# A change to a kernel

A Trainium2 kernel in Tile. Each change is traced through the code before it is run; then its result is given, and at the end why.

## The inputs

From the reference program:

~~~python
D_MODEL = 1024
BATCH = 1
SEQ = 1024
DEPTH = 1
D_SSM = 384
SSM_GROUP = 16
N_SSM_GROUPS = D_SSM // SSM_GROUP
SSM_STATE = 64
POOL_WINDOWS = (2, 4, 8, 16)
N_POOL_GROUPS = len(POOL_WINDOWS)
POOL_GROUP = 64
D_POOL = N_POOL_GROUPS * POOL_GROUP
MAX_WINDOW = max(POOL_WINDOWS)
SGU_HEADS = 6
SGU_HEAD_DIM = 64
D_SGU = SGU_HEADS * SGU_HEAD_DIM
CHUNK = 128
D_MIX = D_SSM + D_POOL + D_SGU
D_IN = D_SSM + D_POOL + 2 * D_SGU
D_FF = ((8 * D_MODEL // 3 + 255) // 256) * 256
EPS = 1e-6
kernel_name = "hybrid_s5_pool_sgu_trunk"
_first_inputs = setup_inputs
_narrow_inputs = setup_inputs
~~~

The reference program's inputs, by name, type and shape:

~~~text
x: float32 [1, 1024, 1024]
g_mix: float32 [1, 1024]
w_in: float32 [1, 1024, 1408]
A_re: float32 [1, 24, 64]
A_im: float32 [1, 24, 64]
log_dt: float32 [1, 24]
B_re: float32 [1, 24, 64, 16]
B_im: float32 [1, 24, 64, 16]
C_re: float32 [1, 24, 16, 64]
C_im: float32 [1, 24, 16, 64]
D_skip: float32 [1, 384]
w_glu: float32 [1, 384, 384]
b_glu: float32 [1, 384]
w_pool: float32 [1, 4, 64, 64]
pool_scale: float32 [1, 256]
sgu_ln_g: float32 [1, 384]
sgu_ln_b: float32 [1, 384]
w_spatial: float32 [1, 6, 128, 128]
b_spatial: float32 [1, 6, 128]
w_out: float32 [1, 1024, 1024]
g_ffn: float32 [1, 1024]
w_gate: float32 [1, 1024, 2816]
w_up: float32 [1, 1024, 2816]
w_down: float32 [1, 2816, 1024]
g_final: float32 [1024]
~~~

## The kernel

This version passes the check below. Parts that the changes do not touch are left out, as marked.

~~~python
import math
from contextlib import ExitStack
from itertools import zip_longest
import numpy as np
import concourse.bass as bass
import concourse.tile as tile
from concourse import mybir
from concourse._compat import with_exitstack
F32 = mybir.dt.float32
F32R = mybir.dt.float32r
I32 = mybir.dt.int32
AF = mybir.ActivationFunctionType
ALU = mybir.AluOpType
PSUM = bass.MemoryType.PSUM
P = 128
D = 1024
NT = 1024
KD = D // P
DFF = 2816
NF = DFF // P
D_SSM = 384
G = 24
CH = 16
NS = 64
L = 8
EPS = 1e-6
WINDOWS = (2, 4, 8, 16)
NCW, NCR, NCC, NDO, NDR = (int(v) for v in '0,1,6,9,24'.split(","))
N4, N5, NSB, NWO = (int(v) for v in '11,9,4,6'.split(","))
SEQ = '0v1woBu2uuup'
SEQ2 = 'aVYqYYAGb'
KA = [int(c) for c in '567']
KB = [k for k in (3, 4, 0, 1, 2, 5, 6, 7) if k not in KA]
ENG = dict(e.split(":") for e in 'sq:00111011,wq:001,tc:101,ts:010,m1:101,m2:001,ps:01010,vl:100,ln:0,wl:01111110,wo:01111111,vq:000,vv:111,vs:000,t1:0000,t2:0110,T2:0010,T3:0010,T4:0000,gs:1111,fl:0001,cq:0,pw:1,gz:0001,rs:0000,dg:0,am:00,fg:1001,fa:0011'.split(","))
NVT = 2
NWARM = 11
NTAIL = 4
@with_exitstack
def trunk(ctx: ExitStack, tc: tile.TileContext, A, O):
    nc = tc.nc
    V, S, GP, PE, SY = nc.vector, nc.scalar, nc.gpsimd, nc.tensor, nc.sync
    mult, add, sub = ALU.mult, ALU.add, ALU.subtract
    def en(key, i=0, default="0"):
        v = ENG.get(key, default)
        return GP if v[i % len(v)] == "1" else V
    const = ctx.enter_context(tc.tile_pool(name="const", bufs=1))
    dram = ctx.enter_context(tc.tile_pool(name="dram", bufs=1, space=bass.MemoryType.DRAM))
    sc4, scK, scR = ExitStack(), ExitStack(), ExitStack()
    kst = scK.enter_context(tc.tile_pool(name="kst", bufs=1, side="right"))
    bigp = sc4.enter_context(tc.tile_pool(name="bigp", bufs=1))
    s4 = sc4.enter_context(tc.tile_pool(name="s4", bufs=N4))
    s5 = sc4.enter_context(tc.tile_pool(name="s5", bufs=N5))
    x1d = dram.tile([P, 8, 2, 512], F32, name="x1d")
    actd = dram.tile([NF // 2, 7, P, 512], F32, name="actd")
    td = dram.tile([NF // 2, 4, P, 512], F32, name="td")
    def slot(shape, dt, name):
        return s4.tile(shape, dt, tag="s4", name=name)
    def slot5(shape, dt, name):
        return s5.tile(shape, dt, tag="s5", name=name)
    ident = const.tile([P, P], F32, tag="ident", name="ident")
    ones = const.tile([P, P], F32, tag="ones", name="ones")
    pcol = const.tile([P, 32], F32, tag="pcol", name="pcol")
    ssm = kst.tile([P, 3, G], F32, tag="ssm", name="ssm")
    S.dma_start(pcol, A["pcol"])
    GP.memset(ones, 1.0)
    warm = const.tile([P, 1], F32, tag="warm", name="warm")
    S.activation(warm, ones[:, 0:1], AF.Square)
    g_mix, pscale, b_glu, bsp = pcol[:, 0:8], pcol[:, 8:10], pcol[:, 10:13], pcol[:, 13:19]
    winv, sgn, nsgn = pcol[:, 19:21], pcol[:, 21:22], pcol[:, 22:23]
    def rsqrt(dst, src, shape, pool, eng):
        bits = pool.tile(shape, I32, tag="rs_i", name="rs_i", bufs=2)
        t = pool.tile(shape, F32, tag="rs_t", name="rs_t", bufs=2)
        vh = pool.tile(shape, F32, tag="rs_v", name="rs_v", bufs=2)
        V.tensor_scalar(bits, src.bitcast(I32), -0.5, float(0x5F3759DF), mult, add)
        eng.tensor_scalar(vh, src, -0.5, None, mult)
        y = bits.bitcast(F32)
        for it in range(3):
            eng.tensor_tensor(t, y, y, mult)
            eng.tensor_tensor(t, t, vh, mult)
            o = dst if it == 2 else y
            eng.scalar_tensor_tensor(o, t, 1.5, y, add, mult)
    def inv_rms(dst, ss, pool, rest=None, e=V):
        bits = pool.tile([P, 1], I32, tag="ir_i", name="ir_i", bufs=3)
        t = pool.tile([P, 1], F32, tag="ir_t", name="ir_t", bufs=3)
        vh = pool.tile([P, 1], F32, tag="ir_v", name="ir_v", bufs=3)
# ... lines 86 to 95 left out
    def sm(name, dt=F32):
        return kst.tile([P, G], dt, tag="sm_" + name, name="sm_" + name)
# ... lines 98 to 115 left out
    def sincos(sn, cs, th, e):
        k, r, z, h, m, n, t, u = (sm(x) for x in ("sk", "sr", "sz", "sh", "smm", "snn", "st", "su"))
        RND = 12582912.0
# ... lines 119 to 150 left out
    pw = kst.tile([P, 2, 9, G], F32, tag="pw", name="pw")
    pw_r, pw_i = pw[:, 0], pw[:, 1]
    pw_is = kst.tile([P, 8, G], F32, tag="pw_is", name="pw_is")
    mag8 = sm("mag8")
    f_re, f_ims = sm("fre"), sm("fims")
    ecs = kst.tile([P, 8, 2, G], F32, tag="ecs", name="ecs")
    ec, es = ecs[:, :, 0], ecs[:, :, 1]
    def ssm_params():
        e = V
        dt, mag, th = sm("dt"), sm("mag"), sm("th")
        cs, sn = ecs[:, 7, 0], ecs[:, 7, 1]
        t, u, den = sm("t1"), sm("t2"), sm("den")
        exp_(dt, ldt, e)
        e.tensor_tensor(th, a_im, dt, mult)
        e.tensor_tensor(mag, a_re, dt, mult)
        exp_(mag, mag, e)
        sincos(sn, cs, th, e)
        e.memset(pw_r[:, 0], 1.0)
        e.memset(pw_i[:, 0], 0.0)
        ar, ai = pw_r[:, 1], pw_i[:, 1]
        e.tensor_tensor(ar, mag, cs, mult)
        e.tensor_tensor(ai, mag, sn, mult)
        e.tensor_tensor(den, a_re, a_re, mult)
        e.tensor_tensor(t, a_im, a_im, mult)
        e.tensor_tensor(den, den, t, add)
        V.reciprocal(den, den)
        e.scalar_tensor_tensor(t, ar, -1.0, a_re, add, mult)
        e.tensor_tensor(u, ai, a_im, mult)
        e.tensor_tensor(t, t, u, add)
        e.tensor_tensor(f_re, t, den, mult)
        e.tensor_tensor(u, ai, a_re, mult)
        e.scalar_tensor_tensor(t, ar, -1.0, a_im, add, mult)
        e.tensor_tensor(u, u, t, sub)
        e.tensor_tensor(u, u, den, mult)
        e.tensor_scalar(f_ims, u, sgn, None, mult)
        e = en('pw')
        t4, u4 = (kst.tile([P, 2, 4, G], F32, tag="pt_" + x, name="pt_" + x) for x in "tu")
        for m in (1, 2, 4):
            br, bi = (z[:, m:m + 1, :].unsqueeze(1).to_broadcast([P, 2, m, G]) for z in (pw_r, pw_i))
            src = pw[:, :, 1:m + 1]
            e.tensor_tensor(t4[:, :, :m], src, br, mult)
            e.tensor_tensor(u4[:, :, :m], src, bi, mult)
            e.tensor_tensor(pw_r[:, m + 1:2 * m + 1], t4[:, 0, :m], u4[:, 1, :m], sub)
            e.tensor_tensor(pw_i[:, m + 1:2 * m + 1], t4[:, 1, :m], u4[:, 0, :m], add)
        e.tensor_scalar(pw_is, pw_i[:, 0:8], sgn, None, mult)
        e = en('cq')
        e.tensor_tensor(mag, mag, mag, mult)
        e.tensor_tensor(mag, mag, mag, mult)
        e.tensor_tensor(mag8, mag, mag, mult)
        csquare(e, ecs[:, 7], ecs[:, 7])
        csquare(e, ecs[:, 7], ecs[:, 7])
        csquare(e, ecs[:, 7], ecs[:, 0])
        for q in range(6):
            csquare(e, ecs[:, q], ecs[:, q + 1])
    def csquare(e, z, o):
        sq, d = (kst.tile([P, 2, G], F32, tag="q_" + x, name="q_" + x) for x in "sd")
        n = sm("q_n")
        e.tensor_tensor(sq, z, z, mult)
        if e is V:
            e.scalar_tensor_tensor(d[:, 1], z[:, 0], 2.0, z[:, 1], mult, mult)
        else:
            e.tensor_tensor(d[:, 1], z[:, 0], z[:, 1], mult)
            e.tensor_scalar(d[:, 1], d[:, 1], 2.0, None, mult)
        e.tensor_tensor(d[:, 0], sq[:, 0], sq[:, 1], sub)
        e.tensor_tensor(n, sq[:, 0], sq[:, 1], add)
        e.tensor_scalar(n, n, -1.0, 2.0, mult, add)
        e.tensor_tensor(o, d, n.unsqueeze(1).to_broadcast([P, 2, G]), mult)
    G8 = 8
    def state_in(i):
        wp, wq = slot5([P, G8, L, CH], F32, f"wp{i}"), slot5([P, G8, L, CH], F32, f"wq{i}")
        w = slot5([P, G8, P], F32, f"wt{i}")
        gs = slice(i * G8, (i + 1) * G8)
        def bb(t):
            return t[:, gs].unsqueeze(2).to_broadcast([P, G8, L, CH])
        def bw(t):
            return t[:, 0:8, gs].rearrange("p t g -> p g t").unsqueeze(3).to_broadcast([P, G8, L, CH])
        V.tensor_tensor(wp, bb(bq[:, 0]), bw(pw_r), mult)
        en('wq', i).tensor_tensor(wq, bb(bq[:, 1]), bw(pw_is), mult)
        V.tensor_tensor(wp, wp, wq, add)
        for q in range(2):
            pw = py(f"wtr{i}{q}")
            for g in range(4):
                PE.transpose(pw[:, g * P:(g + 1) * P], wp[:, q * 4 + g].rearrange("p s c -> p (s c)"), ident)
            S.copy(w[:, q * 4:q * 4 + 4], pw.rearrange("p (g m) -> p g m", g=4))
        return w
    def tables(i):
        c, s = slot5([P, G8, P], F32, f"tabc{i}"), slot5([P, G8, P], F32, f"tabs{i}")
        tb = slot5([P, 2, G8, 64], F32, f"tbt{i}")
        tmp, tmp2 = tb[:, 0], tb[:, 1]
        gs = slice(i * G8, (i + 1) * G8)
        GP.memset(c[:, :, 0:1], 1.0)
        GP.memset(s[:, :, 0:1], 0.0)
        for q in range(7):
            m = 1 << q
            bc = ec[:, q, gs].unsqueeze(2).to_broadcast([P, G8, m])
            bs = es[:, q, gs].unsqueeze(2).to_broadcast([P, G8, m])
            o = slice(m, 2 * m)
            e, f = en('tc', i), en('ts', i, '1')
            e.tensor_tensor(c[:, :, o], c[:, :, 0:m], bc, mult)
            e.tensor_tensor(tmp[:, :, 0:m], s[:, :, 0:m], bs, mult)
# ... lines 251 to 256 left out
    xhl = [bigp.tile([P, 2, KD // 2, NT], F32R, tag=f"big{i}", name=f"xhl{i}") for i in range(2)]
    def xs(hl, k, c):
        return xhl[k // 4][:, hl, k % 4, c]
    psA = ExitStack()
    ps = psA.enter_context(tc.tile_pool(name="ps", bufs=1, space=PSUM))
    def pm(name, shape=(P, 512)):
        return ps.tile(list(shape), F32, tag="pm", name=name, bufs=4)
    def py(name, shape=(P, 512)):
        return ps.tile(list(shape), F32, tag="py", name=name, bufs=2)
    def px(name, shape=(P, 512)):
        return ps.tile(list(shape), F32, tag="px", name=name, bufs=2)
    scA = ExitStack()
    scV, scO = ExitStack(), ExitStack()
    pv = scV.enter_context(tc.tile_pool(name="pv", bufs=1))
    pa = scA.enter_context(tc.tile_pool(name="pa", bufs=1, side="right"))
    def mm3(out, lh, ll, rh, rl, start, stop):
        PE.matmul(out, lh, rh, start=start, stop=False)
        PE.matmul(out, lh, rl, start=False, stop=False)
        PE.matmul(out, ll, rh, start=False, stop=stop)
    def load_w(k, c0, n, e, eh=S):
        raw = pa.tile([P, 384], F32, tag="wraw", name=f"wraw{c0}_{k}", bufs=3)
        SY.dma_start(raw[:, :n], A["w_in"][k * P:(k + 1) * P, c0:c0 + n])
        w = pa.tile([P, 2, 384], F32R, tag="w3", name=f"w{c0}_{k}", bufs=8)
        (S.copy if eh is S else eh.tensor_copy)(w[:, 0, :n], raw[:, :n])
        e.tensor_tensor(w[:, 1, :n], raw[:, :n], w[:, 0, :n], sub)
        return w
    wm = py("warm")
    for i in range(NWARM):
        PE.matmul(wm[:, 0:P], ones, ones, start=True, stop=True)
    zap = [(pm if i < 4 else px)(f"za{i}") for i in range(6)]
    sqs = slot([P, NT], F32, "sqs")
    par = slot5([P, 2, G, CH], F32, "parB")
    btmp = slot5([P, 2, G, CH], F32, "btmp")
    for k in range(KD):
        xr = slot([P, NT], F32, f"xr{k}")
        halves = [slice(0, 512), slice(512, NT)] if k == 0 else [slice(0, NT)]
        for q, c in enumerate(halves):
            (S if q else SY).dma_start(xr[:, c], A["xT"][:, k, c])
        w = load_w(k, 0, 384, V, V if k == 0 else S)
        if k == 0:
            S.dma_start(ssm, A["ssm"])
            S.dma_start(ident, A["ident"])
            S.dma_start(par, A["sB"][:, 0:2])
        for c in halves:
            S.activation(xs(0, k, c), xr[:, c], AF.Copy, scale=g_mix[:, k:k + 1])
        for c in halves:
            V.scalar_tensor_tensor(xs(1, k, c), xr[:, c], g_mix[:, k:k + 1], xs(0, k, c), mult, sub)
        if k == 0:
            S.activation(sqs, xr, AF.Square)
        else:
            sq = slot5([P, NT], F32, f"sq{k}")
            S.activation(sq, xr, AF.Square)
            en('sq', k, '1').tensor_tensor(sqs, sqs, sq, add)
        for m in range(3):
            for h in range(2):
                ms, hs = slice(m * P, (m + 1) * P), slice(h * 512, (h + 1) * 512)
                mm3(zap[m * 2 + h], w[:, 0, ms], w[:, 1, ms], xs(0, k, hs), xs(1, k, hs), k == 0, k == KD - 1)
    with tc.high_priority():
        pq = py("ssq", (P, 8))
        for n in range(8):
            PE.matmul(pq[:, n:n + 1], sqs[:, n * P:(n + 1) * P], ones[:, 0:1], start=True, stop=True)
        rstd = kst.tile([P, 8], F32, tag="rstd", name="rstd")
        msq = kst.tile([P, 8], F32, tag="msq", name="msq")
        V.tensor_scalar(msq, pq, 1.0 / D, EPS, mult, add)
        rsqrt(rstd, msq, [P, 8], const, V)
        dg = slot([P, 8, P], F32, "dg")
        V.tensor_tensor(dg, ident.unsqueeze(1).to_broadcast([P, 8, P]), rstd.unsqueeze(2).to_broadcast([P, 8, P]), mult)
        rsb = slot([P, NT], F32, "rsb")
        for hb in range(2):
            pr = py(f"rsb{hb}")
            for n in range(4):
                PE.matmul(pr[:, n * P:(n + 1) * P], ones, dg[:, hb * 4 + n], start=True, stop=True)
            S.copy(rsb[:, hb * 512:(hb + 1) * 512], pr)
    zdram = dram.tile([D_SSM, 8, P], F32, name="zdram")
    zf = [slot([P, 8, P], F32, f"zf{m}") for m in range(3)]
    for m in range(3):
        for h in range(2):
            hs = slice(h * 512, (h + 1) * 512)
            o = zf[m].rearrange("p s j -> p j s")[:, h * 64:(h + 1) * 64]
            V.tensor_tensor(o, zap[m * 2 + h].rearrange("p (j s) -> p j s", s=8), rsb[:, hs].rearrange("p (j s) -> p j s", s=8), mult)
        SY.dma_start(zdram[m * P:(m + 1) * P], zf[m])
    ssm_params()
    bq = kst.tile([P, 2, G, CH], F32, tag="bq", name="bq")
    def bcc(a):
        return a.unsqueeze(2).to_broadcast([P, G, CH])
    e = V
    e.tensor_tensor(bq[:, 0], par[:, 0], bcc(f_re), mult)
    e.tensor_tensor(btmp[:, 0], par[:, 1], bcc(f_ims), mult)
    e.tensor_tensor(bq[:, 0], bq[:, 0], btmp[:, 0], add)
    e.tensor_tensor(bq[:, 1], par[:, 1], bcc(f_re), mult)
    e.tensor_tensor(btmp[:, 1], par[:, 0], bcc(f_ims), mult)
    e.tensor_tensor(bq[:, 1], bq[:, 1], btmp[:, 1], sub)
    def load_u(i, slot5=slot5):
        u = slot5([P, G8, P], F32, f"u{i}")
        for s in range(8):
            src = zdram[i * P:(i + 1) * P, s].rearrange("(g c) j -> c g j", c=CH)
            (SY if s % 2 else S).dma_start(u[(7 - s) * CH:(8 - s) * CH], src)
        return u
    wsr = slot([P, 6, P], F32, "wsr")
    msk = pa.tile([P, P], F32, tag="msk", name="msk")
    S.dma_start(msk, A["mask"])
    S.dma_start(wsr, A["wsT"])
    wsh, wsl = slot([P, 6, P], F32R, "wsh"), slot([P, 6, P], F32R, "wsl")
    GP.tensor_tensor(wsr, wsr, msk.unsqueeze(1).to_broadcast([P, 6, P]), mult)
    S.copy(wsh, wsr)
    GP.tensor_tensor(wsl, wsr, wsh, sub)
    def swap(dst, src):
        SY.dma_start(dst[0:64], src[64:128])
        S.dma_start(dst[64:128], src[0:64])
    def scan_block(i):
# ... lines 367 to 369 left out
        h = slot5([P, G8, P], F32, f"h{i}")
        hs = slot5([P, G8, P], F32, f"hs{i}")
        GP.memset(h[:, :, 0:1], 0.0)
        for q in range(2):
            pxx = py(f"x{i}{q}")
            for g in range(4):
                gl = q * 4 + g
                PE.matmul(pxx[:, g * P:(g + 1) * P], w[:, gl], u[:, gl], start=True, stop=True)
            S.copy(h[:, q * 4:q * 4 + 4, 1:], pxx.rearrange("p (g m) -> p g m", g=4)[:, :, 0:P - 1])
        swap(hs, h)
        V.tensor_tensor(h, h, tc_, mult)
        en('m1', i).tensor_tensor(hs, hs, ts_, mult)
        V.tensor_tensor(h, h, hs, add)
        for g in range(G8):
            gg = i * G8 + g
            V.tensor_tensor_scan(h[:, g], mag8[:, gg:gg + 1].to_broadcast([P, P]), h[:, g], 0.0, mult, add)
        swap(hs, h)
        V.tensor_tensor(h, h, tc_, mult)
        en('m2', i).tensor_tensor(hs, hs, ts_, mult)
        V.tensor_tensor(h, h, hs, sub)
        return h
    hs_, yT, ub = {}, {}, []
    def yt(k, h):
        if (k, h) not in yT:
            yT[k, h] = slot([P, 2, 512], F32R, f"yT{k}_{h}")
        return yT[k, h]
    def z_b():
        wb = [load_w(k, 384, 256, en('wl', k, '1')) for k in range(KD)]
        for m in range(2):
            ub.append(slot([P, NT], F32, f"ub{m}"))
            for h in range(2):
                pz = pm(f"zb{m}{h}")
                for k in range(KD):
                    ms, hs = slice(m * P, (m + 1) * P), slice(h * 512, (h + 1) * 512)
                    mm3(pz, wb[k][:, 0, ms], wb[k][:, 1, ms], xs(0, k, hs), xs(1, k, hs), k == 0, k == KD - 1)
                V.tensor_tensor(ub[m][:, hs], pz, rsb[:, hs], mult)
    wpr = pa.tile([P, 2, P], F32, tag="wpr", name="wpr")
    wph = kst.tile([P, 2, 2, P], F32R, tag="wph", name="wph")
    pinv = kst.tile([P, 2, 16], F32, tag="pinv", name="pinv")
    S.dma_start(wpr, A["wpool"])
    S.dma_start(pinv, A["pinv"])
    S.copy(wph[:, 0], wpr)
    GP.tensor_tensor(wph[:, 1], wpr, wph[:, 0], sub)
    def shifted_sum(e, dst, src, d, p0):
        e.tensor_tensor(dst[p0:, d:], src[p0:, d:], src[p0:, 0:NT - d], add)
        V.tensor_copy(dst[p0:, 0:d], src[p0:, 0:d])
    def pool_mix(m):
        w1, w2 = slot([P, NT], F32, f"pw1_{m}"), slot([P, NT], F32, f"pw2_{m}")
        shifted_sum(en('ps', 0), w1, ub[m], 1, 0)
        if m == 0:
            shifted_sum(en('ps', 1), w2, w1, 2, 64)
        else:
            shifted_sum(en('ps', 2), w2, w1, 2, 0)
            shifted_sum(en('ps', 3), w1, w2, 4, 0)
            shifted_sum(en('ps', 4), w2, w1, 8, 64)
        for p, w in ((slice(0, 64), w1), (slice(64, P), w2)):
            V.tensor_tensor(w[p, 0:16], w[p, 0:16], pinv[p, m], mult)
            V.scalar_tensor_tensor(w2[p], w[p], winv[p, m:m + 1], ub[m][p], mult, sub)
        for h in range(2):
            hs = slice(h * 512, (h + 1) * 512)
            phl = slot([P, 2, 512], F32R, f"phl{m}{h}")
            S.copy(phl[:, 0], w2[:, hs])
            GP.tensor_tensor(phl[:, 1], w2[:, hs], phl[:, 0], sub)
            pz = px(f"pl{m}{h}")
            mm3(pz, wph[:, 0, m], wph[:, 1, m], phl[:, 0], phl[:, 1], True, True)
            y = yt(3 + m, h)
            S.mul(y[:, 0], pz, pscale[:, m:m + 1])
            V.scalar_tensor_tensor(y[:, 1], pz, pscale[:, m:m + 1], y[:, 0], mult, sub)
    lngb = pv.tile([P, 2, 384], F32, tag="lngb", name="lngb")
    S.dma_start(lngb, A["lngb"])
    st6 = kst.tile([P, 8, 6], F32, tag="st6", name="st6")
    mv = kst.tile([P, 8, 2], F32, tag="mv", name="mv")
    lrs = kst.tile([P, 8], F32, tag="lrs", name="lrs")
    wv, wu, mx = [], [], []
    def z_v(b):
        if not wv:
            wv.extend(load_w(k, 1024, 384, en('wl', k, '1')) for k in range(KD))
        bs = slice(4 * b, 4 * b + 4)
        vt = pv.tile([P, 4, 384], F32, tag="vt", name=f"vt{b}", bufs=NVT)
        for n in range(4 * b, 4 * b + 4):
            pz = pm(f"zv{n}")
            c = slice(n * P, (n + 1) * P)
            for k in range(KD):
                mm3(pz[:, 0:384], xs(0, k, c), xs(1, k, c), wv[k][:, 0], wv[k][:, 1], k == 0, k == KD - 1)
            v = vt[:, n % 4]
            S.activation(v, pz[:, 0:384], AF.Gelu_apprx_tanh, scale=rstd[:, n:n + 1])
            V.bn_stats(st6[:, n], v)
            V.bn_aggr(mv[:, n], st6[:, n])
        V.tensor_scalar(lrs[:, bs], mv[:, bs, 1], EPS, None, add)
        rsqrt(lrs[:, bs], lrs[:, bs], [P, 4], const, V)
        for n in range(4 * b, 4 * b + 4):
            v = vt[:, n % 4]
            V.scalar_tensor_tensor(v, v, mv[:, n, 0:1], lngb[:, 0], sub, mult)
            V.scalar_tensor_tensor(v, v, lrs[:, n:n + 1], lngb[:, 1], mult, add)
        vhl = [slot([P, 2, 4, P], F32R, f"vhl{b}{i}") for i in range(3)]
        for i in range(3):
            v = vt[:, :, i * P:(i + 1) * P]
            S.copy(vhl[i][:, 0], v)
            en('vl', i).tensor_tensor(vhl[i][:, 1], v, vhl[i][:, 0], sub)
        if not mx:
            mx.extend(slot([P, 8, P], F32, f"mx{i}") for i in range(3))
        for h in range(6):
            pz = px(f"sp{h}{b}")
            c = slice((h % 2) * 64, (h % 2) * 64 + 64)
            mm3(pz[:, 0:256], wsh[:, h], wsl[:, h], vhl[h // 2][:, 0, :, c], vhl[h // 2][:, 1, :, c], True, True)
            S.activation(mx[h // 2][:, bs, c], pz[:, 0:256].rearrange("p (n d) -> p n d", n=4), AF.Identity, bias=bsp[:, h:h + 1])
    def z_u(n):
        if not wu:
            wu.extend(load_w(k, 640, 384, en('wl', k, '1')) for k in range(KD))
        pz = pm(f"zu{n}")
        c = slice(n * P, (n + 1) * P)
        for k in range(KD):
            mm3(pz[:, 0:384], xs(0, k, c), xs(1, k, c), wu[k][:, 0], wu[k][:, 1], k == 0, k == KD - 1)
        gu = pa.tile([P, 384], F32, tag="gu", name=f"gu{n}", bufs=2)
        S.activation(gu, pz[:, 0:384], AF.Gelu_apprx_tanh, scale=rstd[:, n:n + 1])
        pt = px(f"yc{n}", (P, 384))
        for i in range(3):
            V.tensor_tensor(gu[:, i * P:(i + 1) * P], gu[:, i * P:(i + 1) * P], mx[i][:, n], mult)
            PE.transpose(pt[:, i * P:(i + 1) * P], gu[:, i * P:(i + 1) * P], ident)
        h, c = n // 4, slice((n % 4) * P, (n % 4) * P + P)
        for i in range(3):
            y = yt(5 + i, h)
            S.copy(y[:, 0, c], pt[:, i * P:(i + 1) * P])
            V.tensor_tensor(y[:, 1, c], pt[:, i * P:(i + 1) * P], y[:, 0, c], sub)
    nwo = nwt = 0
    def wo_tile(name):
        nonlocal nwt
        nwt += 1
        return (po if (nwt - 1) % 6 < 3 else pb).tile([P, 2, 512], F32R, tag="wo", name=name, bufs=3)
    def load_wo(k, h):
        nonlocal nwo
        nwo += 1
        if nwo <= 3:
            raw = slot5([P, 2, 512], F32, f"oraw{k}_{h}")[:, 0]
        else:
            raw = pb.tile([P, 512], F32, tag="oraw", name=f"oraw{k}_{h}", bufs=2)
        SY.dma_start(raw, A["w_out"][k * P:(k + 1) * P, h * 512:(h + 1) * 512])
        w = wo_tile(f"wo{k}_{h}")
        S.copy(w[:, 0], raw)
        en('wo', k).tensor_tensor(w[:, 1], raw, w[:, 0], sub)
        return w
    un = 0
    for st in SEQ:
# ... lines 513 to 516 left out
        elif st in "vw":
            z_v("vw".index(st))
            if st == "w":
                scV.close()
                po = scO.enter_context(tc.tile_pool(name="po", bufs=1, reuse_waits="tile"))
# ... lines 522 to 531 left out
    pb = scB.enter_context(tc.tile_pool(name="pb", bufs=1, reuse_waits="tile"))
    sb = scB.enter_context(tc.tile_pool(name="sb", bufs=NSB, reuse_waits="tile"))
    def slotb(shape, dt, name):
        return sb.tile(shape, dt, tag="sb", name=name)
    x1 = {}
    def x1v(n, h):
        return x1[n][:, h]
    def out_tile(ks, w, h, n, first):
        pz = pm(f"wo{h}{n}{int(first)}")
        c = slice((n % 4) * P, (n % 4) * P + P)
        for q, k in enumerate(ks):
            y = yt(k, n // 4)
            mm3(pz, y[:, 0, c], y[:, 1, c], w[k][:, 0], w[k][:, 1], q == 0, q == len(ks) - 1)
        V.tensor_tensor(x1v(n, h), pz, x1v(n, h), add)
    def out_part_a(ks, h):
        w = {k: load_wo(k, h) for k in ks} if h else wa0
        for n in range(8):
            if h == 0:
                x1[n] = slot5([P, 2, 512], F32, f"x1_{n}")
                SY.dma_start(x1[n], A["xtok"][:, n].rearrange("p (h d) -> p h d", h=2))
            out_tile(ks, w, h, n, True)
    def out_part_b(ks, after):
        if 2 * len(ks) <= NWO:
            w = [{k: load_wo(k, h) for k in ks} for h in range(2)]
            for n in range(8):
                for h in range(2):
                    out_tile(ks, w[h], h, n, False)
                after(n)
        else:
            for h in range(2):
                w = {k: load_wo(k, h) for k in ks}
                for n in range(8):
                    out_tile(ks, w, h, n, False)
                    if h:
                        after(n)
# ... lines 567 to 570 left out
    bigS = bigp.tile([P, 8192], F32, tag="big0", name="bigS")
    vv = bigS[:, 0:3456].rearrange("p (g t c) -> p g t c", g=G, t=9)
    tt = bigS[:, 3456:6528].rearrange("p (g m) -> p g m", g=G)
    vq = bigS[:, 6528:6528 + 1152].rearrange("p (g t c) -> p g t c", g=G8, t=9)
    kall = bigS[0:CH, 6528:6528 + 1536].rearrange("p (g m) -> p g m", g=G // 2)
    def s5_weights():
        GP.tensor_scalar(parc[:, 0], parc[:, 0], sgn, -1.0, mult, mult)
        for i in range(3):
            gs = slice(i * G8, (i + 1) * G8)
            def bc(t):
                return t[:, gs].unsqueeze(2).to_broadcast([P, G8, 9, CH])
            def bw(t):
                return t[:, :, gs].rearrange("p t g -> p g t").unsqueeze(3).to_broadcast([P, G8, 9, CH])
            en('vv', i, '1').tensor_tensor(vv[:, gs], bc(parc[:, 0]), bw(pw_r), mult)
            en('vq', i).tensor_tensor(vq, bc(parc[:, 1]), bw(pw_i), mult)
            en('vs', i).tensor_tensor(vv[:, gs], vv[:, gs], vq, sub)
        GP.memset(tt, 0.0)
        GP.tensor_tensor(dsk, dsk, ident[0:CH, 0:CH].unsqueeze(1).to_broadcast([CH, G, CH]), mult)
        for hf in range(2):
            for q in range(3):
                pk = py(f"k{hf}{q}")
                for g in range(4):
                    gg = hf * 12 + q * 4 + g
                    PE.matmul(pk[0:CH, g * P:(g + 1) * P], bq[:, 0, gg], vv[:, gg, 0:8].rearrange("p t c -> p (t c)"), start=True, stop=True)
                S.copy(kall[:, q * 4:q * 4 + 4], pk[0:CH].rearrange("p (g m) -> p g m", g=4))
            GP.tensor_tensor(kall[:, :, 0:CH], kall[:, :, 0:CH], dsk[:, hf * 12:hf * 12 + 12], add)
            for s in range(8):
                (SY if s % 2 else S).dma_start(tt[(7 - s) * CH:(8 - s) * CH, hf * 12:hf * 12 + 12, s * CH:], kall[:, :, 0:P - s * CH])
    gT = bigp.tile([P, 3, 2, NT], F32R, tag="big1", name="gT")
    def s5_out(i):
        u = load_u(i, slotb)
        yg = slotb([P, 8, P], F32, f"yg{i}")
        for q in range(2):
            pyy = py(f"y{i}{q}")
            for g in range(4):
                g8 = q * 4 + g
                gg = i * G8 + g8
                o = pyy[:, g * P:(g + 1) * P]
                PE.matmul(o, u[:, g8], tt[:, gg], start=True, stop=False)
                PE.matmul(o, hs_[i][:, g8], vv[:, gg, 1:9].rearrange("p t c -> p (t c)"), start=False, stop=True)
            ov = yg.rearrange("p s (g c) -> p g s c", c=CH)[:, q * 4:q * 4 + 4]
            S.activation(ov, pyy.rearrange("p (g s c) -> p g s c", g=4, s=8), AF.Gelu_apprx_tanh)
        for q in range(2):
            pt = px(f"gt{i}{q}")
            for s in range(4):
                PE.transpose(pt[:, s * P:(s + 1) * P], yg[:, q * 4 + s], ident)
            pv = pt.rearrange("p (s j) -> p s j", s=4)
            hv = gT[:, i, 0].rearrange("p (j s) -> p s j", s=8)[:, q * 4:q * 4 + 4]
            lv = gT[:, i, 1].rearrange("p (j s) -> p s j", s=8)[:, q * 4:q * 4 + 4]
            S.copy(hv, pv)
            V.tensor_tensor(lv, pv, hv, sub)
    def glu():
        wg = []
        for k in range(3):
            raw = pb.tile([P, 512], F32, tag="oraw", name=f"graw{k}", bufs=2)
            SY.dma_start(raw[:, 0:384], A["w_glu"][k * P:(k + 1) * P])
            w = wo_tile(f"wg{k}")
            S.copy(w[:, 0, 0:384], raw[:, 0:384])
            V.tensor_tensor(w[:, 1, 0:384], raw[:, 0:384], w[:, 0, 0:384], sub)
            wg.append(w)
        for h in range(2):
            hs = slice(h * 512, (h + 1) * 512)
            for m in range(3):
                pz = px(f"glu{h}{m}")
                ms = slice(m * P, (m + 1) * P)
                for k in range(3):
                    mm3(pz, wg[k][:, 0, ms], wg[k][:, 1, ms], gT[:, k, 0, hs], gT[:, k, 1, hs], k == 0, k == 2)
                t = slotb([P, 2, 512], F32, f"glt{h}{m}")
                S.activation(t[:, 0], pz, AF.Sigmoid, bias=b_glu[:, m:m + 1])
                GP.tensor_tensor(t[:, 1], gT[:, m, 0, hs], gT[:, m, 1, hs], add)
                V.tensor_tensor(t[:, 0], t[:, 0], t[:, 1], mult)
                y = yt(m, h)
                S.copy(y[:, 0], t[:, 0])
                V.tensor_tensor(y[:, 1], t[:, 0], y[:, 0], sub)
    wd = A["w_down"].rearrange("(p q r) c -> p q r c", q=2, r=P)
    a, b = slice(0, 512), slice(512, 1024)
    def behind(first, *later):
        for i in later:
            tc.add_manual_dep(i.ins, first.ins.name, mybir.DependencyInfo(mybir.DependencyClass.NoSync, mybir.DependencyReason.DATA), reason="order")
    class Rights:
        def __init__(o, k):
            o.p, h = divmod(k, 2)
            o.c, o.n = slice(h * 256, h * 256 + 256), f"{o.p}{h}"
        def load(o, first):
            o.r = [tr.tile([P, 2, 256], F32, tag=f"t{q}", name=f"t{q}_{o.n}") for q in range(2)]
            o.x = tr.tile([P, 256], F32, tag="x", name=f"tx_{o.n}")
            for q, r in enumerate(o.r):
                i = SY.dma_start(r, wd[o.p, q].rearrange("r (q c) -> r q c", q=2)[:, :, o.c])
                if first is not None:
                    behind(first, i)
        def sums(o, first):
            r0, r1 = o.r
            behind(first, V.tensor_tensor(o.x, r0[:, 1], r1[:, 1], add))
            behind(first, V.tensor_tensor(r0[:, 1], r0[:, 1], r0[:, 0], add))
            V.tensor_tensor(r1[:, 1], r1[:, 1], r0[:, 1], add)
            V.tensor_tensor(r1[:, 0], r1[:, 0], r1[:, 1], add)
        def store(o, first):
            r0, r1 = o.r
            for d, t in ((td[o.p, 2, :, o.c], o.x), (td[o.p, 3, :, o.c], r0[:, 1]), (td[o.p, 0:2, :, o.c].rearrange("q r c -> r q c"), r1)):
                i = SY.dma_start(d, t)
                if first is not None:
                    behind(first, i)
    yi = 0
    for st in SEQ2:
# ... lines 675 to 682 left out
            pool_mix("pq".index(st))
        elif st == "G":
            glu()
    bb = [bigp.tile([P, 2, 4, NT], F32R, tag=f"big{1 - i}", name=f"bb{i}") for i in range(2)]
    vec = const
    def ffn_norm(n):
        ffn_norm_(n)
        if n == E0:
            g0.load()
        if n == E1:
            g0.prep("A1")
    def ffn_norm_(n):
        if n == 0:
            gffn.append(slot([P, 2, 512], F32, "gffn"))
            S.dma_start(gffn[0], A["g_ffn"])
        hn = slotb([P, 2, 512], F32, f"hn{n}")
        S.activation(hn, x1[n], AF.Square, accum_out=ssf[:, n:n + 1])
        S.dma_start(x1d[:, n], x1[n])
        GP.tensor_tensor(hn, x1[n], gffn[0], mult)
        pv = []
        for h in range(2):
            pt = (py if h else px)(f"h2t{n}{h}")
            for q in range(4):
                PE.transpose(pt[:, q * P:(q + 1) * P], hn[:, h, q * P:(q + 1) * P], ident)
            pv.append(pt.rearrange("p (k t) -> p k t", k=4))
        c = slice(n * P, (n + 1) * P)
        if n < 4:
            for h in range(2):
                S.copy(bb[h][:, 0, :, c], pv[h])
                V.tensor_tensor(bb[h][:, 1, :, c], pv[h], bb[h][:, 0, :, c], sub)
            return
        if n == 4:
            t2r.extend(slot5([P, 2, 512], F32, f"t2r{q}") for q in range(2))
        m = slice((n - 4) * P, (n - 3) * P)
        t1 = slotb([P, 2, 512], F32, f"t1{n}")[:, 0].rearrange("p (k t) -> p k t", k=4)
        V.tensor_tensor(t1, pv[0], bb[0][:, 0, :, m], sub)
        en('t1', n).tensor_tensor(t1, t1, bb[0][:, 1, :, m], sub)
        S.copy(bb[1][:, 0, :, c], pv[1])
        V.tensor_tensor(bb[1][:, 1, :, c], pv[1], bb[1][:, 0, :, c], sub)
        for q in range(2):
            V.tensor_tensor(t2r[q][:, :, m], pv[1][:, 2 * q:2 * q + 2], t1[:, 2 * q:2 * q + 2], sub)
        S.copy(bb[0][:, 0, :, c], t1)
        en('t2', n).tensor_tensor(bb[0][:, 1, :, c], t1, bb[0][:, 0, :, c], sub)
    t2r, gffn = [], []
    ssf = const.tile([P, 8], F32, tag="ssf", name="ssf")
    scK.close()
    crx = scR.enter_context(tc.tile_pool(name="crx", bufs=4, side="right", reuse_waits="tile"))
    def split(src, n, name):
        hi, lo = (slot5([P, NT], F32R, x + name)[:, 0:n] for x in "hl")
        S.copy(hi, src)
        V.tensor_tensor(lo, src, hi, sub)
        return hi, lo
    class Half:
        def __init__(o, p, j):
            o.p, o.j, o.P, o.w = p, j, {}, {}
            o.n = f"{p}{j}"
        def load(o):
            o.r = [crx.tile([P, NT], F32, tag="r", name=f"r{q}{o.n}") for q in range(2)]
            for q in (1, 0):
                o.ld = SY.dma_start(o.r[q], A["w_gu"][2 * o.p + q, :, o.j])
            r2 = o.r[1]
            o.add(r2[:, 0:512], r2[:, 512:])
        def add(o, dst, src):
            GP.dma_start(dst, src, accum_op=add)
        def split(o, src, wn):
            hl = slot5([P, NT], F32R, wn + o.n)
            hi, lo = hl[:, 0:512], hl[:, 512:]
            S.copy(hi, src)
            V.tensor_tensor(lo, src, hi, sub)
            o.w[wn] = hi, lo
        def prep(o, wn):
            r1, r2 = o.r
            a, b = slice(0, 512), slice(512, 1024)
            if wn == "A1":
                h, l = split(r1, NT, "a" + o.n)
                o.w["A11"], o.w["A12"] = (h[:, a], l[:, a]), (h[:, b], l[:, b])
            elif wn == "S1":
                o.split(r2[:, a], "S1")
                o.add(r2[:, a], r1[:, a])
            elif wn == "S2":
                o.split(r2[:, a], "S2")
                o.add(r2[:, a], r1[:, b])
                o.add(r1[:, a], A["w_gu"][2 * o.p + 1, :, o.j, a])
            else:
                o.split(dict(S4=r2[:, a], S3=r1[:, a], A22=r2[:, b])[wn], wn)
        def prod(o, i, wn, bn):
            pz = (px if i in (5, 4) else py if i == 3 else pm)(f"p{i}{o.n}")
            h, l = o.w[wn]
            for kt in range(4):
                ks = slice(kt * P, (kt + 1) * P)
                rh, rl = b_op(bn, kt)
                mm3(pz, h[:, ks], l[:, ks], rh, rl, kt == 0, kt == 3)
            o.P[i] = pz
        def first(o):
            a = slice(0, 512)
            if o is not g0:
                o.prep("A1")
            o.prod(1, "A11", "B11")
            o.prep("S1")
            o.prod(2, "A12", "B21")
            o.c1, o.c2 = (cc.tile([P, NT], F32, tag="c", name=f"c{q}{o.n}") for q in range(2))
            S.copy(o.c2[:, a], o.P[1])
            o.last1 = V.tensor_tensor(o.c1[:, a], o.P[2], o.c2[:, a], add)
            o.prod(5, "S1", "T1")
# ... lines 787 to 790 left out
        def second(o):
            for _ in o.steps():
                pass
        def steps(o):
            a, b = slice(0, 512), slice(512, 1024)
            o.prod(6, "S2", "T2")
            V.tensor_tensor(o.c2[:, a], o.c2[:, a], o.P[6], sub)
            V.tensor_tensor(o.c1[:, b], o.c2[:, a], o.P[5], sub)
            o.prep("S3")
            yield
            o.prod(7, "S3", "T3")
            V.tensor_tensor(o.c2[:, a], o.P[7], o.c2[:, a], add)
            V.tensor_tensor(o.c2[:, b], o.c2[:, a], o.P[5], sub)
# ... lines 804 to 813 left out
                en('rs', 2 * o.j + q, '0101').tensor_tensor(c, c, rsf, mult)
# ... lines 815 to 824 left out
    ct = scC.enter_context(tc.tile_pool(name="ct", bufs=3, reuse_waits="tile"))
    cc = scC.enter_context(tc.tile_pool(name="cc", bufs=NCC, reuse_waits="tile"))
    tr = scC.enter_context(tc.tile_pool(name="tr", bufs=1, reuse_waits="tile"))
    rsf = scC.enter_context(tc.tile_pool(name="cs", bufs=1, reuse_waits="tile")).tile([P, NT], F32, tag="rsf", name="rsf")
    def ffn_rms():
        r8 = const.tile([P, 8], F32, tag="r8", name="r8")
        V.tensor_scalar(r8, ssf, 1.0 / D, EPS, mult, add)
        rsqrt(r8, r8, [P, 8], const, V)
        dg = ct.tile([P, NT], F32, tag="t", name="dgf").rearrange("p (n t) -> p n t", n=8)
        en('dg').tensor_tensor(dg, ident.unsqueeze(1).to_broadcast([P, 8, P]), r8.unsqueeze(2).to_broadcast([P, 8, P]), mult)
        for hb in range(2):
            pr = px(f"rsf{hb}")
            for n in range(4):
                PE.matmul(pr[:, n * P:(n + 1) * P], ones, dg[:, hb * 4 + n], start=True, stop=True)
            S.copy(rsf[:, hb * 512:(hb + 1) * 512], pr)
    tt_ = {}
    def b_op(name, kt):
        if name == "B11":
            return bb[0][:, 0, kt, 0:512], bb[0][:, 1, kt, 0:512]
        if name == "T1":
            return bb[0][:, 0, kt, 512:], bb[0][:, 1, kt, 512:]
        if name == "B21":
            return bb[1][:, 0, kt, 0:512], bb[1][:, 1, kt, 0:512]
        if name == "B22":
            return bb[1][:, 0, kt, 512:], bb[1][:, 1, kt, 512:]
        t = tt_[name, kt]
        return t[:, 0], t[:, 1]
    ntt = 0
    def t_slot(name):
        nonlocal ntt
        ntt += 1
        return slot([P, 2, 512], F32R, name) if ntt <= N4 else ct.tile([P, 2, 512], F32R, tag="t", name=name)
    def t_ops():
        for name in ("T2", "T3", "T4"):
            for kt in range(4):
# ... lines 860 to 864 left out
                if name == "T3":
                    hi, lo = b_op("B11", kt)
                    if kt % 2 == 0:
                        wt = ct.tile([P, NT], F32, tag="t", name=f"w{name}{kt}")
# ... lines 869 to 890 left out
    NH = NF
    H = [g0] + [Half(*divmod(k, 2)) for k in range(1, NH)]
    R = [Rights(k) for k in range(NH)]
    def middle(k):
        ld = H[k + 1].ld if k + 1 < NH else None
        if k:
            R[k - 1].sums(H[k - 1].last)
            R[k - 1].store(ld)
        R[k].load(ld)
        if k > 1 and k % 2 == 0:
            lefts(k // 2 - 1, H[k - 2], H[k - 1])
# ... lines 902 to 934 left out
    def dpool(name, bufs):
        return ctx.enter_context(tc.tile_pool(name=name, bufs=bufs, reuse_waits="tile"))
    dr, do, dm = dpool("dr", 1), dpool("do", 9), dpool("dm", 1)
    pd = ctx.enter_context(tc.tile_pool(name="pd", bufs=8, space=PSUM, reuse_waits="tile"))
    cs = {}
    for i in range(2):
        for h in range(2):
            cs[i, h] = dm.tile([P, 4, 512], F32, tag=f"c{i}{h}", name=f"c{i}{h}")
    uu = [dm.tile([P, 2, 512], F32, tag=f"uu{n}", name=f"uu{n}") for n in range(4)]
    junk = dm.tile([P, 512], F32, tag="junk", name="junk")
    gfin = dm.tile([P, 2, 512], F32, tag="gfin", name="gfin")
    fss = vec.tile([P, 8, 2], F32, tag="fss", name="fss")
    LEFT = {1: 0, 5: 1, 2: 2, 4: 3, 6: 4, 7: 5, 3: 6}
    def right(i, p):
        if i in (1, 2, 3):
            return wd[p, int(i > 1), :, b if i == 3 else a]
        return td[p, {4: 0, 6: 1, 7: 2, 5: 3}[i]]
    def ops(i, p):
        t = early.pop((i, p))
        tv = t.rearrange("p (q c) -> p q c", q=2)
        h, l = (do.tile([P, 2, 512], F32R, tag="o", name=f"o{y}{i}_{p}") for y in "hl")
        S.copy(h, tv)
        V.tensor_tensor(l, tv, h, sub)
        return [(h[:, q], l[:, q]) for q in range(2)]
    def square(c, ss):
        S.activation(junk, c, AF.Square, accum_out=ss)
    def final_lo():
        ms, r = (vec.tile([P, 4], F32, tag=f"f{x}4", name=f"f{x}4") for x in "mr")
# ... lines 963 to 974 left out
    def final_hi(n):
        o = uu[n]
        r = vec.tile([P, 1], F32, tag="rr", name=f"fr{n}", bufs=3)
# ... lines 978 to 994 left out
    SLOTS = (15, 14, 13, 12, 11, 10, 9, 8, 26, 22, 19, 18, 25, 21, 17, 16, 24, 23, 20, 7, 6, 5, 4, 3, 2, 1, 0)
    ORDER = (1, 2, 5, 6, 3, 7, 4)
    NP = NF // 2
# ... lines 998 to 1000 left out
    for v in range(len(SLOTS)):
        i, p = place[v]
        early[i, p] = dr.tile([P, NT], F32, tag=f"r{v}", name=f"d{i}_{p}")
    for m, (i, p) in enumerate(todo):
        if m >= len(SLOTS):
            early[i, p] = dr.tile([P, NT], F32, tag=f"r{SLOTS[m % len(SLOTS)]}", name=f"d{i}_{p}")
# ... lines 1007 to 1011 left out
    def acc(c, x, op=add):
        V.tensor_tensor(c, c, x, op)
# ... lines 1014 to 1041 left out
    for i in ORDER:
        pz = [pd.tile([P, 512], F32, tag="pd", name=f"q{i}{n}") for n in range(4)]
        tail = NTAIL if i == ORDER[-1] else 1
        order = [(q, n) for q in range(NP - tail) for n in range(4)]
# ... lines 1046 to 1102 left out
def unlayout(o):
    return np.ascontiguousarray(np.asarray(o).transpose(1, 0, 2).reshape(1, NT, D))
def kernel(**inputs):
    import concourse.bacc as _bacc
    from concourse.bass_utils import run_bass_kernel_spmd as _run
    nc = _bacc.Bacc("TRN2", target_bir_lowering=False, num_devices=1)
    arrays = layout({k: np.asarray(v) for k, v in inputs.items()})
    A = {k: nc.dram_tensor(f"in_{k}", v.shape, mybir.dt.from_np(v.dtype), kind="ExternalInput").ap() for k, v in arrays.items()}
    O = {"out": nc.dram_tensor("out_0_dram", (P, 8, D), F32, kind="ExternalOutput").ap()}
    with tile.TileContext(nc, schedule_with_timeline_sim=True) as tc:
        trunk(tc, A, O)
    r = _run(nc, [{f"in_{k}": v for k, v in arrays.items()}], core_ids=[0])
    return unlayout(r.results[0]["out_0_dram"])
~~~

## The check

Each version is built for the chip and then run in the instruction-level simulator with its race detector on. The run must end, and the outputs must be finite and agree with the reference within bounds. A version can fail by a data race, a semaphore race, a deadlock, NaN or inf, wrong values, a read of memory that it has not written, or a refusal by the build. The simulator fills memory that was never written with NaN and refuses most reads of bytes that still belong to an earlier tile. Tile gives a tile its slot at its first write; tiles of one tag take their slots in the order in which the code first writes them, while other ready work may be reordered; a deadlock over slots is found when the kernel is built.

## Change 1, to the kernel above

~~~diff
--- before.py
+++ after.py
@@ -31,7 +31,7 @@
 SEQ2 = 'aVYqYYAGb'
 KA = [int(c) for c in '567']
 KB = [k for k in (3, 4, 0, 1, 2, 5, 6, 7) if k not in KA]
-ENG = dict(e.split(":") for e in 'sq:00111011,wq:001,tc:101,ts:010,m1:101,m2:001,ps:01010,vl:100,ln:0,wl:01111110,wo:01111111,vq:000,vv:111,vs:000,t1:0000,t2:0110,T2:0010,T3:0010,T4:0000,gs:1111,fl:0001,cq:0,pw:1,gz:0001,rs:0000,dg:0,am:00,fg:1001,fa:0011'.split(","))
+ENG = dict(e.split(":") for e in 'sq:0,wq:001,tc:101,ts:010,m1:101,m2:001,ps:01010,vl:100,ln:0,wl:0,wo:0,vq:000,vv:111,vs:000,t1:0000,t2:0110,T2:0010,T3:0010,T4:0000,gs:1111,fl:0001,cq:0,pw:1,gz:0001,rs:0000,dg:0,am:00,fg:1001,fa:0011'.split(","))
 NVT = 2
 NWARM = 11
 NTAIL = 4
@@ -43,6 +43,9 @@
     def en(key, i=0, default="0"):
         v = ENG.get(key, default)
         return GP if v[i % len(v)] == "1" else V
+    def behind(first, *later):
+        for i in later:
+            tc.add_manual_dep(i.ins, first.ins.name, mybir.DependencyInfo(mybir.DependencyClass.NoSync, mybir.DependencyReason.DATA), reason="order")
     const = ctx.enter_context(tc.tile_pool(name="const", bufs=1))
     dram = ctx.enter_context(tc.tile_pool(name="dram", bufs=1, space=bass.MemoryType.DRAM))
     sc4, scK, scR = ExitStack(), ExitStack(), ExitStack()
@@ -272,7 +275,7 @@
     def mm3(out, lh, ll, rh, rl, start, stop):
         PE.matmul(out, lh, rh, start=start, stop=False)
         PE.matmul(out, lh, rl, start=False, stop=False)
-        PE.matmul(out, ll, rh, start=False, stop=stop)
+        return PE.matmul(out, ll, rh, start=False, stop=stop)
     def load_w(k, c0, n, e, eh=S):
         raw = pa.tile([P, 384], F32, tag="wraw", name=f"wraw{c0}_{k}", bufs=3)
         SY.dma_start(raw[:, :n], A["w_in"][k * P:(k + 1) * P, c0:c0 + n])
@@ -311,7 +314,13 @@
             for h in range(2):
                 ms, hs = slice(m * P, (m + 1) * P), slice(h * 512, (h + 1) * 512)
                 mm3(zap[m * 2 + h], w[:, 0, ms], w[:, 1, ms], xs(0, k, hs), xs(1, k, hs), k == 0, k == KD - 1)
+    zdram = dram.tile([D_SSM, 8, P], F32, name="zdram")
+    zf = [slot([P, 8, P], F32, f"zf{m}") for m in range(3)]
+    def zhalf(m, h):
+        return zf[m].rearrange("p s j -> p j s")[:, h * 64:(h + 1) * 64]
     with tc.high_priority():
+        for i in range(6):
+            S.copy(zhalf(i // 2, i % 2), zap[i].rearrange("p (j s) -> p j s", s=8))
         pq = py("ssq", (P, 8))
         for n in range(8):
             PE.matmul(pq[:, n:n + 1], sqs[:, n * P:(n + 1) * P], ones[:, 0:1], start=True, stop=True)
@@ -322,19 +331,20 @@
         dg = slot([P, 8, P], F32, "dg")
         V.tensor_tensor(dg, ident.unsqueeze(1).to_broadcast([P, 8, P]), rstd.unsqueeze(2).to_broadcast([P, 8, P]), mult)
         rsb = slot([P, NT], F32, "rsb")
+    def rms_free(last):
         for hb in range(2):
             pr = py(f"rsb{hb}")
             for n in range(4):
-                PE.matmul(pr[:, n * P:(n + 1) * P], ones, dg[:, hb * 4 + n], start=True, stop=True)
+                i = PE.matmul(pr[:, n * P:(n + 1) * P], ones, dg[:, hb * 4 + n], start=True, stop=True)
+                if not n:
+                    behind(last, i)
             S.copy(rsb[:, hb * 512:(hb + 1) * 512], pr)
-    zdram = dram.tile([D_SSM, 8, P], F32, name="zdram")
-    zf = [slot([P, 8, P], F32, f"zf{m}") for m in range(3)]
-    for m in range(3):
-        for h in range(2):
-            hs = slice(h * 512, (h + 1) * 512)
-            o = zf[m].rearrange("p s j -> p j s")[:, h * 64:(h + 1) * 64]
-            V.tensor_tensor(o, zap[m * 2 + h].rearrange("p (j s) -> p j s", s=8), rsb[:, hs].rearrange("p (j s) -> p j s", s=8), mult)
-        SY.dma_start(zdram[m * P:(m + 1) * P], zf[m])
+        for m in range(3):
+            for h in range(2):
+                hs = slice(h * 512, (h + 1) * 512)
+                o = zhalf(m, h)
+                V.tensor_tensor(o, o, rsb[:, hs].rearrange("p (j s) -> p j s", s=8), mult)
+            SY.dma_start(zdram[m * P:(m + 1) * P], zf[m])
     ssm_params()
     bq = kst.tile([P, 2, G, CH], F32, tag="bq", name="bq")
     def bcc(a):
@@ -450,7 +460,10 @@
             pz = pm(f"zv{n}")
             c = slice(n * P, (n + 1) * P)
             for k in range(KD):
-                mm3(pz[:, 0:384], xs(0, k, c), xs(1, k, c), wv[k][:, 0], wv[k][:, 1], k == 0, k == KD - 1)
+                last = mm3(pz[:, 0:384], xs(0, k, c), xs(1, k, c), wv[k][:, 0], wv[k][:, 1], k == 0, k == KD - 1)
+            if n == 0:
+                with tc.high_priority():
+                    rms_free(last)
             v = vt[:, n % 4]
             S.activation(v, pz[:, 0:384], AF.Gelu_apprx_tanh, scale=rstd[:, n:n + 1])
             V.bn_stats(st6[:, n], v)
@@ -644,9 +657,6 @@
                 V.tensor_tensor(y[:, 1], t[:, 0], y[:, 0], sub)
     wd = A["w_down"].rearrange("(p q r) c -> p q r c", q=2, r=P)
     a, b = slice(0, 512), slice(512, 1024)
-    def behind(first, *later):
-        for i in later:
-            tc.add_manual_dep(i.ins, first.ins.name, mybir.DependencyInfo(mybir.DependencyClass.NoSync, mybir.DependencyReason.DATA), reason="order")
     class Rights:
         def __init__(o, k):
             o.p, h = divmod(k, 2)
@@ -698,7 +708,7 @@
         hn = slotb([P, 2, 512], F32, f"hn{n}")
         S.activation(hn, x1[n], AF.Square, accum_out=ssf[:, n:n + 1])
         S.dma_start(x1d[:, n], x1[n])
-        GP.tensor_tensor(hn, x1[n], gffn[0], mult)
+        V.tensor_tensor(hn, x1[n], gffn[0], mult)
         pv = []
         for h in range(2):
             pt = (py if h else px)(f"h2t{n}{h}")
~~~

### Trace

**Step 1, the hunks in order.**
- `ENG`: `sq`, `wl` and `wo` become "0", so those elementwise ops move from GpSimd to Vector.
- `behind` moves up to the head of `trunk`; its old definition further down goes.
- `mm3` now returns its third matmul.
- `zdram` and `zf` are declared before the high-priority block. `zhalf(m, h)` names a strided half of `zf[m]`. Six `S.copy` drain `zap[0..5]` (tags pm x4, px x2) into `zf` (tag s4).
- The rsb broadcast (tag py), the scaling by `rsb` and `SY.dma_start(zdram[...], zf[m])` move into `rms_free(last)`.
- `z_v` keeps `last`, and at `n == 0` calls `rms_free(last)`.
- `ffn_norm_`: the product `hn` moves from GpSimd to Vector.

**Step 2, engine moves.** Is each operand legal on Vector? `sqs`, `sq`, `raw`, `w[:, 0]`, `x1[n]`, `gffn[0]` and `hn` are all SBUF tiles, fp32 or fp32r, starting at partition 0. Both inputs of each op therefore start in the same quadrant. `en('sq', k, '1')` indexes `v[k % 1]`, which gives "0" and thus V, and `wl` and `wo` behave alike. Nothing new reaches PSUM from GpSimd, so these moves close.

**Step 3, `behind` and `mm3`.** Are the names bound before use? `Rights` calls `behind` from the same enclosing function, now defined earlier, with the same body. `mm3` returns the instruction whose `.ins` `behind` takes. Both ends of the new edge are on PE: the zv0 matmul at k=7, and rsb matmul n=0 of each hb. `last` is traced before those matmuls. It needs the `wv` loads, the `xs` operands and a pm bank, and none of these needs `rsb`. There is no cycle through this edge.

**Step 4, draining zap.** `zap[0..3]` hold the four pm banks and `zap[4..5]` the two px banks. For i=0 the copy writes `zf[0]`, j 0..63 across all s; for i=1, j 64..127; for i=5, `zf[2]`, j 64..127. Source and destination are both [128, 64, 8] views, fp32, PSUM to SBUF on Scalar. Each zap group ends with its stop matmul at k == KD - 1, before the copies in code order, so each copy has its writer. Once copied, the pm banks are free for `zv0` without waiting for `rsb`.

**Step 5, the s4 slots.** N4 is 11. First writes go sqs, xr0..xr7 (9), then zf0 and zf1 (11), and zf2 takes the slot of a finished xr. dg, wsr, wsh and wsl follow into slots of finished xr tiles; `rsb` is first written in `rms_free`. The xr tiles have ended with their squares and `xs` splits. The long-lived tiles by then are zf0..2, dg, wsr, wsh, wsl, and then rsb, eight in all, so `rsb` finds a slot. No lock over slots shows in the printed lines.

**Step 6, the py banks in `rms_free`.** `rsb0` and `rsb1` use two py banks. Each gets four single matmuls with start=True over disjoint 128-column quarters. The Trainium skill's PSUM page says a starting matmul clears written bits over the bank and not data, so quarters that do not accumulate keep their values. `S.copy` then reads the whole bank after its four writers. This closes.

**Step 7, in-place scaling.** `V.tensor_tensor(o, o, rsb[...], mult)` reads and writes the same elements, same view, SBUF fp32. `zf` was written by `S.copy`, and `rsb` by two `S.copy` calls covering 0..511 and 512..1023. For m=2, h=1 the range is `rsb[:, 512:1024]`, already written. The values equal the former products. This closes.

**Step 8, who writes `zdram` before its first read?** The only writer is now `SY.dma_start(zdram[m * P:(m + 1) * P], zf[m])` in `rms_free`. The only call is in `z_v`, under `if n == 0`, reached in `z_v(0)`. The reader is `load_u`, with `src = zdram[i * P:(i + 1) * P, s]...` and eight DMAs into `u`.

The order of calls is set by `for st in SEQ` with `SEQ = '0v1woBu2uuup'`, which the diff leaves alone. The printed branch sends "v" and "w" to `z_v("vw".index(st))`. Thus trip 0 is st='0', trip 1 is st='v' and calls `z_v(0)`, trip 2 is st='1', trip 3 is st='w'.

The branch for the digits, and the head of `scan_block`, are left out. Still, `scan_block(i)` uses `w[:, gl]`, `u[:, gl]`, `tc_` and `ts_` without a printed definition. `hs_[i]` is later read in `s5_out` for each i, and the digits 0, 1, 2 are exactly the indices that produce it. No other printed call to `scan_block` stands before the loop.

**Step 9, trip 0 by hand.** With st='0' and i=0, `load_u(0)` issues DMAs for s=0..7. At s=0, partitions 112..127 of `u` take `zdram[0:128, 0]`; at s=7, partitions 0..15 take `zdram[0:128, 7]`. At this point in the trace no instruction has written any byte of `zdram`: the write that stood right after `zf` was removed, and its replacement is traced in trip 1. Does dependency tracking reorder them? Tile derives RAW, WAR and WAW from the access history in traced order. The later write in `rms_free` becomes a write after this read, so it waits for the read. `tc.high_priority()` changes priority, not that edge. No schedule places the write first.

**Step 10, correction to the reach of the finding.** The later blocks are sound: trip 2 reads `zdram[128:256]` and st='2' reads `zdram[256:384]`, both after `rms_free` has been traced. `z_b` (st='B', trip 5) reads `rsb` after trip 1, and `rstd` in `z_v` is still written in the high-priority block. `s5_out` loads `u` again after all writes. Only block 0's scan input is affected, 128 rows x 8 x 128 fp32 = 512 KiB. `PE.matmul(pxx..., w[:, gl], u[:, gl])` would then turn it into `h0`.

**Step 11, weighing.** The engine moves, zap copies, slots, banks and ordering edges close. One fault remains, and it holds on every schedule: block 0 loads `zdram` before anything writes it. Its bytes are the simulator's never-written NaN, and the first event is the read itself, ahead of any NaN in `h0` or the output. A stop at build over an unwritten tile is a smaller possibility. The forecast is a read of never-written memory.

Verdict before the run: it reads memory that it has not written, or goes out of bounds (chance of passing: 4 in 100).

### Result

The version produced NaN or inf.

~~~text
NonfiniteError: zdram_365 has 16384 nan elements, 100%
~~~

## Trying a fix

Steps 8 and 9 found it. `zdram_365` is `zdram`; 16384 is the 128 x 128 elements of one `load_u` source at one `s`, and 100% says none was written. `z_v(0)`, hence `rms_free`, must be traced before `scan_block(0)`; swapping two letters of `SEQ` does so.

~~~diff
--- before.py
+++ after.py
@@ -28,5 +28,5 @@
 NCW, NCR, NCC, NDO, NDR = (int(v) for v in '0,1,6,9,24'.split(","))
 N4, N5, NSB, NWO = (int(v) for v in '11,9,4,6'.split(","))
-SEQ = '0v1woBu2uuup'
+SEQ = 'v01woBu2uuup'
 SEQ2 = 'aVYqYYAGb'
 KA = [int(c) for c in '567']
~~~

The three stores to `zdram` now precede every `load_u`, so block 0 waits for the one it reads, `m = 0`. The risk is slots: `rsb0` and `rsb1` now come before the scan's py tiles. Printed scan lines use s5 and py only, so the s4 order stands: nine tiles, `wsh`, `wsl`, `rsb`, three `vhl` and three `mx`, fit eleven slots. `z_v(0)` needs nothing from a scan. The left-out lines remain a small doubt. Chance of passing: 88 in 100.

The patched version passed the check.

The pass confirms that block 0's rows of `zdram` are now stored before its loads read them, and that the changed slot order builds; the patched version was not run on a chip. It bears out the left-out digit branch as inferred. This cures the fault and keeps the change, giving up only `0` before `v`. "must be traced before" overstates: `load_u(0)` reads `zdram[0:128]` alone, so only `rms_free`'s store for `m = 0`, with what feeds it, has to precede it.

## Why change 1 failed

The deciding rule is in Tile's dependency tracking and the code: a producer has to be traced before its reader, and priority cannot reverse that. Before the change, the scaling and the stores stood ahead of the `for st in SEQ` loop, which protected block 0. A chip would be harmed too: block 0 would take whatever bytes DRAM held, and no wait leads from the store to that load.

The trace in hindsight. The trace reached the cause but missed the class of the failure: Step 11 forecast "a read of never-written memory", and the checker reported the unwritten bytes of `zdram` as NaN. Steps 8 and 9 decided it.

Step 5 is false in "First writes go sqs, xr0..xr7": `xr0` is loaded before `S.activation(sqs, xr, AF.Square)`, so the order is xr0, sqs, xr1 to xr7. The count of 9 stands.

Steps 8 and 9 inferred the digit branch and the head of `scan_block`, both left out. The message's element count fits one s slice, and the pass of the patched version supports the inference. On slots, the failing version got through the build, where a deadlock would have been found, and so did the patched version with its new order.

To carry over. When the only write of some bytes of a tile moves into a function called later, walk the order of the calls, here the stage string, and check that no reader of those bytes is traced before the write. If one is, trace the write earlier or the reader later, and count the slots again for the new order.
